# A change to a kernel

A Trainium2 kernel in Tile for eight cores. Each change is traced through the code before it is run; then its result is given, and at the end why.

## The inputs

From the reference program:

~~~python
D_MODEL = 1024
BATCH = 1
SEQ = 1024
DEPTH = 2
N_MIXERS = 2
N_A_LAYERS = (DEPTH + 1) // 2
N_B_LAYERS = DEPTH // 2
HGRN_EXPAND = 128
HGRN_HEADS = D_MODEL // HGRN_EXPAND
HGRN_HEAD_K = HGRN_EXPAND
HGRN_HEAD_V = D_MODEL // HGRN_HEADS
HGRN_CHUNK = 32
CONV_WIDTH = 31
D_FF = 4 * D_MODEL
DEEPNORM_ALPHA = (2.0 * DEPTH) ** 0.25
DEEPNORM_BETA = (8.0 * DEPTH) ** -0.25
LN_EPS = 1e-5
RMS_EPS = 1e-6
GATE_EPS = 1e-6
kernel_name = "hgrn2_conformer_interleaved_deepnorm"
_drawn_inputs = setup_float32
def setup_float32(seed: int = 0) -> dict:
    key = jax.random.key(0)
    ks = jax.random.split(key, 20)
    D, F, K = D_MODEL, D_FF, CONV_WIDTH
    beta = DEEPNORM_BETA
    def nrm(k, shape, scale):
        return jax.random.normal(k, shape, jnp.float32) * scale
    x = nrm(ks[0], (BATCH, SEQ, D), 1.0)
    ln_mix_g = 1.0 + nrm(ks[1], (DEPTH, D), 0.02)
    ln_mix_b = nrm(ks[2], (DEPTH, D), 0.02)
    ln_ffn_g = 1.0 + nrm(ks[3], (DEPTH, D), 0.02)
    ln_ffn_b = nrm(ks[4], (DEPTH, D), 0.02)
    ffn_w1 = nrm(ks[5], (DEPTH, D, F), D ** -0.5 * beta)
    ffn_w2 = nrm(ks[6], (DEPTH, F, D), F ** -0.5 * beta)
    col_scale = jnp.concatenate([jnp.ones((2 * D,), jnp.float32), jnp.full((D,), beta, jnp.float32),
                                 jnp.ones((D,), jnp.float32)])
    a_w_in = nrm(ks[7], (N_A_LAYERS, D, 4 * D), D ** -0.5) * col_scale
    a_lb_logits = nrm(ks[8], (N_A_LAYERS, D), 0.5)
    a_norm_g = 1.0 + nrm(ks[9], (N_A_LAYERS, D), 0.02)
    a_w_out = nrm(ks[10], (N_A_LAYERS, D, D), D ** -0.5 * beta)
    b_w_pw1 = nrm(ks[11], (N_B_LAYERS, D, 2 * D), D ** -0.5)
    b_b_pw1 = nrm(ks[12], (N_B_LAYERS, 2 * D), 0.02)
    b_w_dw = nrm(ks[13], (N_B_LAYERS, K, D), K ** -0.5)
    b_b_dw = nrm(ks[14], (N_B_LAYERS, D), 0.02)
    b_ln_g = 1.0 + nrm(ks[15], (N_B_LAYERS, D), 0.02)
    b_ln_b = nrm(ks[16], (N_B_LAYERS, D), 0.02)
    b_w_pw2 = nrm(ks[17], (N_B_LAYERS, D, D), D ** -0.5 * beta)
    b_b_pw2 = nrm(ks[18], (N_B_LAYERS, D), 0.02)
    return {"x": x, "ln_mix_g": ln_mix_g, "ln_mix_b": ln_mix_b, "ln_ffn_g": ln_ffn_g, "ln_ffn_b": ln_ffn_b,
            "ffn_w1": ffn_w1, "ffn_w2": ffn_w2,
            "a_w_in": a_w_in, "a_lb_logits": a_lb_logits, "a_norm_g": a_norm_g, "a_w_out": a_w_out,
            "b_w_pw1": b_w_pw1, "b_b_pw1": b_b_pw1, "b_w_dw": b_w_dw, "b_b_dw": b_b_dw,
            "b_ln_g": b_ln_g, "b_ln_b": b_ln_b, "b_w_pw2": b_w_pw2, "b_b_pw2": b_b_pw2}
def setup_float32(seed=0):
    import zlib
    import numpy as np
    out = dict(_drawn_inputs(seed))
    spreads = {}
    factors = {'a_norm_g': 8.0,
     'b_b_pw1': 8.0,
     'b_b_dw': 7.133,
     'b_ln_g': 8.0,
     'b_ln_b': 8.0,
     'b_b_pw2': 4.16}
    for name, (base, spread) in spreads.items():
        noise = np.random.default_rng([zlib.crc32(name.encode()), seed]).standard_normal(out[name].shape)
        drawn = base * np.exp(spread * noise) if base else spread * noise
        out[name] = __import__('jax').numpy.asarray(drawn.astype(out[name].dtype))
    for name, factor in factors.items():
        out[name] = (out[name] * factor).astype(out[name].dtype)
    return out
def setup_inputs():
    return {k: jnp.asarray(v).astype(jnp.bfloat16) for k, v in setup_float32(0).items()}
~~~

## The kernel

This version passes the check below.

~~~python
import math
import concourse.bass as bass
from concourse import mybir
from concourse.libnrt import ArmIdentity, get_dma_mask_from_physical
BF = mybir.dt.bfloat16
F32 = mybir.dt.float32
AF = mybir.ActivationFunctionType
ALU = mybir.AluOpType
ET = mybir.EngineType
RG = [list(range(8))]
P = 128
KD = 8
ALPHA = math.sqrt(2.0)
IA = 1.0 / ALPHA
SQA = ALPHA ** -0.5
LN_EPS = 1e-5
LN2 = math.log(2.0)
SH = 22.0 * LN2
def input_shard_spec():
    return {}
def kernel(tc, ins, outs):
    nc = tc.nc
    pid = nc.partition_id()
    with (
        tc.tile_pool(name="const", bufs=1) as cp,
        tc.tile_pool(name="ring", bufs=16) as ring,
        tc.tile_pool(name="keep", bufs=1) as kp,
        tc.tile_pool(name="ps", bufs=8, space=bass.MemoryType.PSUM) as pp,
    ):
        _body(tc, nc, pid, ins, outs, cp, ring, kp, pp)
def _rank_of(phys):
    return ArmIdentity(phys, n=512).logical % 8
def _body(tc, nc, pid, ins, outs, cp, ring, kp, pp):
    def bank(name):
        return pp.tile([P, 512], F32, name=name, tag="b")
    def bank_bf(name, n=8):
        return pp.tile([P, n, P], BF, name=name, tag="b")
    def mm(out, lhsT, rhs, start, stop):
        nc.tensor.matmul(out, lhsT, rhs, start=start, stop=stop)
    act = nc.scalar.activation
    V = nc.vector
    G = nc.gpsimd
    x = ins["x"]
    msch = tc.manual_schedule(engines={ET.PE, ET.Activation, ET.Pool, ET.DVE})
    msch.__enter__()
    hp = tc.tile_pool(name="mix", bufs=1)
    mp = hp.__enter__()
    zero_r = mp.tile([P, 512], BF, name="zero_r")
    G.memset(zero_r[:], 0.0)
    zero_l = cp.tile([P, P], BF, name="zero_l")
    G.memset(zero_l[:], 0.0)
    ident = cp.tile([P, P], BF, name="ident")
    G.memset(ident[:], 0.0)
    G.affine_select(out=ident[:], in_=ident[:], compare_op=ALU.not_equal, fill=1.0, base=0,
                    pattern=[[-1, P]], channel_multiplier=1)
    m8 = mp.tile([P, 64, 8], F32, name="m8")
    G.memset(m8[:], 1.0)
    G.memset(m8[:, :, 0:1], 0.0)
    m16 = mp.tile([P, 4, 16], F32, name="m16")
    G.memset(m16[:], 1.0)
    G.memset(m16[:, :, 0:1], 0.0)
    def cbias(val, name):
        t = cp.tile([P, 1], F32, name=name)
        G.memset(t[:], val)
        return t
    b_rms = cbias(1e-6, "b_rms")
    mhalf = cbias(-0.5, "mhalf")
    b_s = cbias(-SH, "b_s")
    mM = mp.tile([P, 4, 16, 8], BF, name="mM")
    G.memset(mM[:], 2.0 ** 44)
    G.affine_select(out=mM[:], in_=mM[:], compare_op=ALU.is_ge, fill=0.0, base=0,
                    pattern=[[0, 4], [-8, 16], [0, 8]], channel_multiplier=1)
    G.affine_select(out=mM[:], in_=mM[:], compare_op=ALU.is_ge, fill=0.0, base=0,
                    pattern=[[0, 4], [8, 16], [1, 8]], channel_multiplier=-1)
    m1 = mp.tile([P, 4, 8, 2, 8], BF, name="m1")
    G.memset(m1[:], 0.0)
    m1t = mp.tile([P, 4, 8, 8], BF, name="m1t")
    G.memset(m1t[:], 1.0)
    G.affine_select(out=m1t[:], in_=m1t[:], compare_op=ALU.is_ge, fill=0.0, base=0,
                    pattern=[[0, 4], [-16, 8], [0, 8]], channel_multiplier=1)
    G.affine_select(out=m1t[:], in_=m1t[:], compare_op=ALU.is_ge, fill=0.0, base=7,
                    pattern=[[0, 4], [16, 8], [0, 8]], channel_multiplier=-1)
    G.tensor_copy(m1[:, :, :, 1, :], m1t[:])
    meanw = mp.tile([P, P], BF, name="meanw")
    G.memset(meanw[:], 1.0 / 128.0)
    ones = cp.tile([P, P], BF, name="ones")
    G.memset(ones[:], 1.0)
    ones1 = ones[0:1, :]
    identA = cp.tile([P, P], BF, name="identA")
    G.tensor_scalar(identA[:], ident[:], ALPHA, None, op0=ALU.mult)
    id64 = cp.tile([P, 64], BF, name="id64")
    G.tensor_tensor(id64[:], ident[:, 0:64], ident[:, 64:128], op=ALU.add)
    w_in = ins["a_w_in"]
    def load_w(idx, name, eng):
        t = mp.tile([P, KD, P], BF, name=name)
        eng.dma_start(
            out=t[:],
            in_=w_in[0, :, bass.ds(pid * P + idx * 1024, P)].rearrange("(k p) f -> p k f", p=P),
        )
        return t
    xT = mp.tile([P, KD, 1024], BF, name="xT")
    xs = []
    for i in range(4):
        t = mp.tile([P, 1024], BF, name=f"xs{i}")
        nc.scalar.dma_start(out=t[:], in_=x[0, i * P:(i + 1) * P, :])
        xs.append(t)
    wq = load_w(0, "wq", nc.sync)
    wf = load_w(1, "wf", nc.sync)
    for k in range(KD):
        nc.sync.dma_start_transpose(out=xT[:, k, 512:1024], in_=x[0, 512:1024, k * P:(k + 1) * P])
        if k == 5:
            wv = load_w(2, "wv", nc.sync)
    wg = load_w(3, "wg", nc.sync)
    nc.scalar.preload_act_table_set("silu_and_others")
    stream, small, gate = [], [], []
    def wchunk(src, name):
        t = ring.tile([P, src.shape[0] // P, src.shape[1]], BF, name=name, tag="w")
        d = nc.sync.dma_start(out=t[:], in_=src.rearrange("(k p) f -> p k f", p=P))
        lag = 3
        if len(stream) >= lag:
            tc.add_manual_dep(d.ins, stream[-lag].ins.name,
                              mybir.DependencyInfo(mybir.DependencyClass.Sync, mybir.DependencyReason.DATA),
                              reason="few weight loads in flight")
        if len(stream) >= 14 and gate:
            tc.add_manual_dep(d.ins, gate.pop().ins.name,
                              mybir.DependencyInfo(mybir.DependencyClass.Sync, mybir.DependencyReason.DATA),
                              reason="the exchange goes first")
        stream.append(d)
        if small:
            small.pop(0)()
        return t
    def wblock(src, rows_, cols, name):
        return [wchunk(src[rows_ + 512 * i:rows_ + 512 * (i + 1), cols:cols + 512], f"{name}_{i}") for i in range(2)]
    vrows = cp.tile([P, P], BF, name="vrows")
    xo = cp.tile([P, 1024], BF, name="xo")
    wdn = cp.tile([31, 1024], BF, name="wdn")
    bdw = cp.tile([1, 1024], BF, name="bdw")
    bp2 = cp.tile([1, 1024], BF, name="bp2")
    def later(dst, src):
        small.append(lambda: nc.sync.dma_start(out=dst, in_=src))
    kp_rows = lambda name: ins[name].rearrange("l (k p) -> (l k) p", p=P)
    later(vrows[96:97, :], ins["a_norm_g"][:, bass.ds(pid * P, P)])
    for r0, n, name in ((0, 16, "ln_mix_g"), (16, 16, "ln_mix_b"), (32, 16, "ln_ffn_g"), (48, 16, "ln_ffn_b"),
                        (64, 16, "b_b_pw1"), (80, 8, "b_ln_g"), (88, 8, "b_ln_b")):
        later(vrows[r0:r0 + n, :], kp_rows(name))
    later(xo[:], x[0, bass.ds(pid * P, P), :])
    later(wdn[:], ins["b_w_dw"][0, :, :])
    later(bdw[:], ins["b_b_dw"][:, :])
    later(bp2[:], ins["b_b_pw2"][:, :])
    wo = [wblock(ins["a_w_out"][0], 0, n * 512, f"wo{n}") for n in range(2)]
    early = [wblock(ins["ffn_w1"][0], 0, ch * 512, f"w1_{ch}") for ch in range(4)]
    def warm(n, rhs=None):
        wb = bank("warm")
        for i in range(n):
            mm(wb[:], zero_l[:], rhs, True, True)
    def t_(name, shape=(P, 512), dt=BF, h=0):
        return mp.tile(list(shape), dt, name=f"{name}{h}")
    def f32t(name, h, shape=(P, 512)):
        return mp.tile(list(shape), F32, name=f"{name}{h}", tag="f32", bufs=9)
    def proj(pairs):
        pss = [bank(f"{n}{h}") for _, n, h in pairs]
        for k in range(KD):
            for (w, n, h), ps in zip(pairs, pss):
                mm(ps[:], w[:, k, :], xT[:, k, h * 512:(h + 1) * 512], k == 0, k == KD - 1)
        return pss
    def proj_v(h):
        vps = bank(f"vps{h}")
        for c in range(4):
            tok = (4 * h + c) * P
            for k in range(KD):
                mm(vps[:, c * P:(c + 1) * P], xT[:, k, tok:tok + P], wv[:, k, :], k == 0, k == KD - 1)
        return vps
    EA, EB, EMq, EMk, kk, Pm, Dc, lin_ = {}, {}, {}, {}, {}, {}, {}, {}
    sq, gs, Vb = {}, {}, {}
    ffs = {}
    us, lm, cc_, dM, dB, args, lin = {}, {}, {}, {}, {}, {}, {}
    flat = lambda ap: ap.rearrange("p a b -> p (a b)")
    def e_(h, fps):
        us[h] = f32t("e", h)
        act(us[h][:], fps[:], AF.Exp, scale=-1.0)
    def u_(h):
        u = f32t("u", h)
        V.tensor_scalar(u[:], us[h][:], 1.0, 1.0e6, op0=ALU.add, op1=ALU.min)
        us[h] = u
    def lm_(h):
        lm[h] = f32t("lm", h)
        act(lm[h][:], us[h][:], AF.Ln)
    def ff_(h):
        ffs[h] = f32t("ff", h)
        act(ffs[h][:], lm[h][:], AF.Exp, scale=-1.0)
    def kk_(h):
        kk[h] = t_("kk", h=h)
        V.tensor_scalar(kk[h][:], ffs[h][:], -1.0, 1.0, op0=ALU.mult, op1=ALU.add)
    def c_(h):
        c = cc_[h] = f32t("c", h, (P, 64, 8))
        V.tensor_tensor_scan(flat(c[:]), flat(m8[:]), lm[h][:], 0.0, ALU.mult, ALU.add)
    def dM_(h):
        c = cc_[h]
        dM[h] = f32t("dM", h, (P, 64, 8))
        V.tensor_tensor(dM[h][:], c[:], c[:, :, 3:4].broadcast_to([P, 64, 8]), op=ALU.subtract)
    def dB_(h):
        c = cc_[h]
        dB[h] = f32t("dB", h, (P, 64, 8))
        G.tensor_tensor(dB[h][:], c[:], c[:, :, 7:8].broadcast_to([P, 64, 8]), op=ALU.subtract)
    def lin_(h):
        lin[h] = mp.tile([P, 4, 16], F32, name=f"lin{h}")
        V.tensor_tensor_scan(flat(lin[h][:]), flat(m16[:]), cc_[h][:, :, 7], 0.0, ALU.mult, ALU.add)
    def args_(h):
        ar = args[h] = mp.tile([P, 5, 64], F32, name=f"args{h}")
        l64 = flat(lin[h][:])
        lex = ar[:, 3, :]
        G.tensor_tensor(lex, l64, cc_[h][:, :, 7], op=ALU.subtract)
        G.tensor_tensor(ar[:, 4, :].rearrange("p (a b) -> p a b", b=16),
                        lin[h][:, :, 15:16].broadcast_to([P, 4, 16]), lin[h][:], op=ALU.subtract)
        for li, g in enumerate((2, 4, 8)):
            a = ar[:, li, :].rearrange("p (n two g) -> p n two g", two=2, g=g)
            lx = lex.rearrange("p (n two g) -> p n two g", two=2, g=g)
            ln_ = l64.rearrange("p (n two g) -> p n two g", two=2, g=g)
            n = 64 // (2 * g)
            mid_ = lx[:, :, 1, 0:1].broadcast_to([P, n, g])
            G.tensor_tensor(a[:, :, 0, :], mid_, ln_[:, :, 0, :], op=ALU.subtract)
            G.tensor_tensor(a[:, :, 1, :], lx[:, :, 1, :], mid_, op=ALU.subtract)
    def EMk_(h):
        EMk[h] = t_("EMk", h=h)
        act(EMk[h][:], flat(dM[h][:]), AF.Exp, bias=b_s[:])
    def EMq_(h):
        EMq[h] = t_("EMq", h=h)
        act(EMq[h][:], flat(dM[h][:]), AF.Exp, scale=-1.0, bias=b_s[:])
    def EB_(h):
        EB[h] = t_("EB", h=h)
        act(EB[h][:], flat(dB[h][:]), AF.Exp)
    def EA_(h):
        EA[h] = t_("EA", h=h)
        act(EA[h][:], flat(cc_[h][:]), AF.Exp, scale=-1.0)
    def Pm_(h):
        Pm[h] = mp.tile([P, 5, 64], BF, name=f"Pm{h}")
        act(Pm[h][:], args[h][:], AF.Exp, scale=-1.0)
        Dc[h] = mp.tile([P, 4], F32, name=f"Dc{h}")
        act(Dc[h][:], lin[h][:, :, 15], AF.Exp, scale=-1.0)
    qA, qM, kB, kM, kE, qI, lev = {}, {}, {}, {}, {}, {}, {}
    v8 = lambda ap: ap.rearrange("p (a b) -> p a b", b=8)
    def level(h, s, li, eng):
        g = (2, 4, 8)[li]
        src = (kB, qA)[s][h]
        if (h, g) not in lev:
            lev[h, g] = t_(f"lev{g}_", h=h)
        n = 64 // (2 * g)
        r = lambda ap: ap.rearrange("p (n two g w) -> p n two g w", two=2, g=g, w=8)
        pr = Pm[h][:, li, :].rearrange("p (n two g) -> p n two g", two=2, g=g)
        eng.tensor_tensor(r(lev[h, g][:])[:, :, s], r(src[:])[:, :, s],
                          pr[:, :, s, :].unsqueeze(3).broadcast_to([P, n, g, 8]), op=ALU.mult)
    def mul(d, name, h, a, b):
        d[h] = t_(name, h=h)
        V.tensor_tensor(d[h][:], a[h][:], b[h][:], op=ALU.mult)
    def kE_(h):
        kE[h] = t_("kE", h=h)
        V.tensor_tensor(v8(kE[h][:]), v8(kB[h][:]), Pm[h][:, 4, :].unsqueeze(2).broadcast_to([P, 64, 8]), op=ALU.mult)
    def qI_(h):
        qI[h] = t_("qI", h=h)
        G.tensor_tensor(v8(qI[h][:]), v8(qA[h][:]), Pm[h][:, 3, :].unsqueeze(2).broadcast_to([P, 64, 8]), op=ALU.mult)
    kET, sA, sB, sC, ops_ = {}, {}, {}, {}, {}
    send = kp.tile([P, 8, P], BF, name="send")
    st_ = [None]
    pM_, p1_, po_, kv_ = {}, {}, {}, {}
    kps_, p1s, mps_, Sb_ = {}, {}, {}, {}
    def kps(h):
        kps_[h] = bank_bf(f"kps{h}", 4)
        for c in range(4):
            nc.tensor.transpose(kps_[h][:, c, :], kE[h][:, c * P:(c + 1) * P], ident[:])
    def kET_(h):
        kET[h] = t_("kET", (P, 4, P), h=h)
        nc.scalar.copy(kET[h][:], kps_[h][:])
    def diag(h):
        for d, name, a, b in ((pM_, "pM", kM, qM), (p1_, "p1", kB, qA)):
            d[h] = bank(f"{name}{h}")
            for c in range(4):
                cs = slice(c * P, (c + 1) * P)
                mm(d[h][:, cs], a[h][:, cs], b[h][:, cs], True, True)
    def sAB_(h):
        sA[h] = t_("sA", h=h)
        V.tensor_tensor(sA[h][:], pM_[h][:], mM[:].rearrange("p a b c -> p (a b c)"), op=ALU.mult)
        sB[h] = t_("sB", h=h)
        V.tensor_tensor(sB[h][:], p1_[h][:], m1[:].rearrange("p a b c d -> p (a b c d)"), op=ALU.mult)
    def levmm(h):
        po = po_[h] = bank(f"po{h}")
        mm(po[:], zero_l[:], zero_r[:], True, False)
        for g in (8, 4, 2):
            w = 8 * g
            for c in range(4):
                for j in range(P // (2 * w)):
                    b = c * P + j * 2 * w
                    mm(po[2 * w * j:2 * w * j + w, b + w:b + 2 * w], lev[h, g][:, b:b + w],
                       lev[h, g][:, b + w:b + 2 * w], False, False)
        mm(po[:], zero_l[:], zero_r[:], False, True)
    def sC_(h):
        sC[h] = t_("sC", h=h)
        nc.scalar.copy(sC[h][:], po_[h][:])
    def kv(h):
        kv_[h] = bank(f"kv{h}")
        for c in range(4):
            cs = slice(c * P, (c + 1) * P)
            mm(kv_[h][:, cs], kET[h][:, c, :], Vb[h][:, cs], True, True)
    def state(h):
        S = st_[0]
        Sb = Sb_[h] = {}
        for c in range(4):
            cs = slice(c * P, (c + 1) * P)
            if S is not None:
                Sb[c] = mp.tile([P, P], BF, name=f"Sb{h}{c}")
                G.tensor_copy(Sb[c][:], S[:])
            Sn = mp.tile([P, P], F32, name=f"S{h}{c}")
            if S is None:
                V.tensor_copy(Sn[:], kv_[h][:, cs])
            elif not (h == 1 and c == 3):
                V.scalar_tensor_tensor(Sn[:], S[:], Dc[h][:, c:c + 1], kv_[h][:, cs], op0=ALU.mult, op1=ALU.add)
            S = Sn
        st_[0] = S
    def out(h):
        Sb = Sb_[h]
        ops = ops_[h] = bank(f"ops{h}")
        for c in range(4):
            cs = slice(c * P, (c + 1) * P)
            mm(ops[:, cs], Vb[h][:, cs], sA[h][:, cs], True, False)
            mm(ops[:, cs], Vb[h][:, cs], sB[h][:, cs], False, False)
            mm(ops[:, cs], Vb[h][:, cs], sC[h][:, cs], False, c not in Sb)
            if c in Sb:
                mm(ops[:, cs], Sb[c][:], qI[h][:, cs], False, True)
    osq, t1, rr = {}, {}, {}
    def osq_(h):
        osq[h] = t_("osq", h=h)
        act(osq[h][:], ops_[h][:], AF.Square)
    def mean(h):
        mps_[h] = bank(f"mps{h}")
        mm(mps_[h][:], meanw[:], osq[h][:], True, True)
    def t1_(h):
        t1[h] = t_("t1", h=h)
        V.scalar_tensor_tensor(t1[h][:], ops_[h][:], ngh[:], gs[h][:], op0=ALU.mult, op1=ALU.mult)
    def rr_(h):
        rl = f32t("rl", h)
        act(rl[:], mps_[h][:], AF.Ln, bias=b_rms[:])
        rr[h] = t_("rr", h=h)
        act(rr[h][:], rl[:], AF.Exp, scale=-0.5)
    def send_(h):
        d = V.tensor_tensor(send[:, 4 * h:4 * h + 4, :].rearrange("p a b -> p (a b)"), t1[h][:], rr[h][:], op=ALU.mult)
        if h == 1:
            gate.append(d)
    def silu(name, ps, h, dst):
        dst[h] = t_(name, h=h)
        act(dst[h][:], ps[:], AF.Silu)
    def cpV(h, vps):
        Vb[h] = t_("V", h=h)
        nc.scalar.copy(Vb[h][:], vps[:])
    def cpV(h, vps):
        Vb[h] = t_("V", h=h)
        nc.scalar.copy(Vb[h][:], vps[:])
    recv = kp.tile([P, 8, P], BF, name="recv")
    warm(8, zero_r[:])
    for i in range(4):
        pt = bank_bf(f"pt{i}")
        for k in range(KD):
            nc.tensor.transpose(pt[:, k, :], xs[i][:, k * P:(k + 1) * P], ident[:])
        V.tensor_copy(xT[:, :, i * P:(i + 1) * P], pt[:])
    (q0,) = proj([(wq, "q", 0)])
    silu("sq", q0, 0, sq)
    nc.scalar.preload_act_table_set("natural_log_exp_and_others")
    (f0,) = proj([(wf, "f", 0)])
    e_(0, f0)
    u_(0)
    lm_(0)
    c_(0)
    ff_(0)
    dM_(0)
    (f1,) = proj([(wf, "f", 1)])
    e_(1, f1)
    u_(1)
    lm_(1)
    dB_(0)
    lin_(0)
    kk_(0)
    args_(0)
    (q1,) = proj([(wq, "q", 1)])
    v0 = proj_v(0)
    (g0,) = proj([(wg, "g", 0)])
    EMk_(0)
    EMq_(0)
    c_(1)
    EA_(0)
    dM_(1)
    lin_(1)
    dB_(1)
    EB_(0)
    Pm_(0)
    mul(kM, "kM", 0, kk, EMk)
    mul(qM, "qM", 0, sq, EMq)
    mul(kB, "kB", 0, kk, EB)
    mul(qA, "qA", 0, sq, EA)
    cpV(0, v0)
    ff_(1)
    level(0, 0, 0, G)
    level(0, 0, 1, G)
    kE_(0)
    level(0, 1, 0, G)
    level(0, 1, 1, V)
    level(0, 0, 2, V)
    level(0, 1, 2, V)
    args_(1)
    kps(0)
    diag(0)
    EMk_(1)
    EB_(1)
    kET_(0)
    kk_(1)
    EMq_(1)
    EA_(1)
    sAB_(0)
    mul(kM, "kM", 1, kk, EMk)
    mul(kB, "kB", 1, kk, EB)
    qI_(0)
    levmm(0)
    Pm_(1)
    sC_(0)
    kv(0)
    cctx = tc.collective(replica_groups=RG, shared_outs=[recv[:]], sems=1)
    cc = cctx.__enter__()
    state(0)
    (g1,) = proj([(wg, "g", 1)])
    nc.scalar.preload_act_table_set("silu_and_others")
    silu("sq", q1, 1, sq)
    silu("gs", g0, 0, gs)
    silu("gs", g1, 1, gs)
    nc.scalar.preload_act_table_set("natural_log_exp_and_others")
    level(1, 0, 0, G)
    level(1, 0, 1, G)
    kE_(1)
    level(1, 0, 2, V)
    mul(qM, "qM", 1, sq, EMq)
    mul(qA, "qA", 1, sq, EA)
    level(1, 1, 0, G)
    level(1, 1, 1, V)
    level(1, 1, 2, V)
    qI_(1)
    out(0)
    v1 = proj_v(1)
    osq_(0)
    cpV(1, v1)
    kps(1)
    kET_(1)
    diag(1)
    mean(0)
    vps_ = bank_bf("vecps")
    nc.tensor.transpose(vps_[:, 0, 0:97], vrows[0:97, :], ident[0:97, 0:97])
    vec = cp.tile([P, 97], F32, name="vec")
    V.tensor_copy(vec[:], vps_[:, 0, 0:97])
    ngh = cp.tile([P, 1], F32, name="ngh")
    V.tensor_scalar(ngh[:], vec[:, 96:97], IA, None, op0=ALU.mult)
    rr_(0)
    t1_(0)
    sAB_(1)
    levmm(1)
    kv(1)
    sC_(1)
    state(1)
    send_(0)
    out(1)
    osq_(1)
    mean(1)
    t1_(1)
    rr_(1)
    send_(1)
    inc = cc.remote_dma_broadcast_einops(recv[:], send[:], remote_sem=cc.sems[0], rearrange="R P S F -> S P R F")
    cc.wait_inc(cc.sems[0], inc, acquire=[recv[:]])
    cctx.__exit__(None, None, None)
    wb = bank("warm")
    for i in range(10):
        mm(wb[:], zero_l[:], zero_r[:], True, True)
    hp.__exit__(None, None, None)
    msch.__exit__(None, None, None)
    with tc.tile_pool(name="tok", bufs=1) as tp, tc.tile_pool(name="tok2", bufs=2) as tp2, \
            tc.manual_schedule(engines={ET.PE, ET.Activation, ET.Pool, ET.DVE}):
        KORD = (0, 2, 1, 3, 4, 5, 6, 7)
        negones = tp.tile([P, P], BF, name="negones")
        G.memset(negones[:], -1.0)
        eps1 = (LN_EPS, cbias(LN_EPS, "eps1"))
        eps2 = (LN_EPS / 2, cbias(LN_EPS / 2, "eps2"))
        zero_t = tp.tile([P, 512], BF, name="zero_t")
        G.memset(zero_t[:], 0.0)
        def ln_stats(ys, eps, pool, copies):
            st = tp2.tile([P, len(ys), 6], F32, name="st", tag="st")
            yb = {}
            mv = tp2.tile([P, 2], F32, name="mv")
            rstd = tp2.tile([P, 1], F32, name="rstd")
            def copy(ps, lo, hi):
                t = tp2.tile([P, hi - lo], BF, name=f"yb{lo}", tag=f"yb{lo}")
                nc.scalar.copy(t[:], ps[:])
                for k in range(lo // P, hi // P):
                    yb[k] = t[:, k * P - lo:(k + 1) * P - lo]
            for n, y in enumerate(ys):
                V.bn_stats(st[:, n, :], y[0][:])
                if copies:
                    copy(*y)
            V.bn_aggr(mv[:], st[:].rearrange("p a b -> p (a b)"))
            if pool:
                ve = tp2.tile([P, 1], F32, name="ve")
                V.tensor_scalar(ve[:], mv[:, 1:2], eps[0], None, op0=ALU.add)
                G.tensor_tensor(rstd[:], ve[:], mhalf[:], op=ALU.pow)
            else:
                lv = tp2.tile([P, 1], F32, name="lv")
                act(lv[:], mv[:, 1:2], AF.Ln, bias=eps[1][:])
                act(rstd[:], lv[:], AF.Exp, scale=-0.5)
            return mv, rstd, yb
        def ln_apply(ys, eps, evac, pool=False):
            mv, rstd, yb = ln_stats(ys, eps, pool, True)
            warm(5, zero_t[:])
            d1 = tp2.tile([P, P], BF, name="d1")
            V.tensor_scalar(d1[:], ident[:], rstd[:], None, op0=ALU.mult)
            d2 = tp2.tile([P, P], BF, name="d2")
            V.tensor_scalar(d2[:], ident[:], rstd[:], mv[:, 0:1], op0=ALU.mult, op1=ALU.mult)
            pts = []
            for q in range(4):
                pt = pp.tile([P, 2, P], F32, name=f"lnT{q}", tag="b")
                for j in range(2):
                    mm(pt[:, j, :], yb[2 * q + j], d1[:], j == 0, False)
                mm(pt[:], negones[:], d2[:].unsqueeze(1).broadcast_to([P, 2, P]), False, True)
                pts.append(pt)
            for k in KORD:
                evac(k, pts[k // 2][:, k % 2, :])
        def ln_full(ys, eps, goff, boff, name):
            pairs = [tp2.tile([P, 2, P], BF, name=f"xt{k}", tag=f"xt{k}") for k in range(4)]
            tiles = [pairs[k // 2][:, k % 2, :] for k in range(KD)]
            def evac(k, ps):
                g_, b_ = vec[:, goff + k:goff + k + 1], vec[:, boff + k:boff + k + 1]
                if k in (2, 3, 6):
                    act(tiles[k], ps, AF.Identity, scale=g_, bias=b_)
                else:
                    V.tensor_scalar(tiles[k], ps, g_, b_, op0=ALU.mult, op1=ALU.add)
            ln_apply(ys, eps, evac)
            xpairs[name] = pairs
            return lambda k: tiles[k]
        xpairs = {}
        YSPLIT = ((0, 512), (512, 896), (896, 1024))
        def out_proj(lhs, wc, extra, order=None):
            def term(ps, i, lo, hi, last):
                n = lo // 512
                mm(ps[:], lhs(i), wc[n][i // 4][:, i % 4, lo - 512 * n:hi - 512 * n], False, last)
            ys = []
            for lo, hi in YSPLIT:
                ps = pp.tile([P, hi - lo], F32, name=f"y{lo}", tag="b")
                ys.append((ps, lo, hi))
            idx = list(order if order is not None else range(4 * len(wc[0])))
            for grp in ([ys[:2], ys[2:]] if order is not None else [[y] for y in ys]):
                for ps, lo, hi in grp:
                    extra(ps, lo, hi)
                for i in idx:
                    for ps, lo, hi in grp:
                        term(ps, i, lo, hi, i == idx[-1])
            return ys
        def resid(xt, idn):
            def f(ps, lo, hi):
                for j in range((hi - lo) // P):
                    mm(ps[:, j * P:(j + 1) * P], xt(lo // P + j), idn[:], j == 0, False)
            return f
        def up_proj(pss, w, xt, first):
            if first:
                (ps,) = pss
                for k in KORD:
                    for j in range(4):
                        mm(ps[:, j * P:(j + 1) * P], w[k // 4][:, k % 4, j * P:(j + 1) * P], xt(k),
                           k == KORD[0] and j == 0, k == KORD[-1] and j == 3)
                return
            for j in range(4):
                ps, o = pss[j * len(pss) // 4], (j % (4 // len(pss))) * P
                for k in range(KD):
                    mm(ps[:, o:o + P], w[k // 4][:, k % 4, j * P:(j + 1) * P], xt(k), k == 0, k == KD - 1)
        def ffn(layer, xt):
            w1, w2 = ins["ffn_w1"], ins["ffn_w2"]
            hT = []
            for ch in range(8):
                w = early.pop(0) if early else wblock(w1[layer], 0, ch * 512, f"w1_{ch}")
                ps = bank(f"h{ch}")
                up_proj([ps], w, xt, ch == 0)
                r = tp2.tile([P, 512], BF, name="relu")
                act(r[:], ps[:], AF.Relu, scale=SQA)
                hh = tp.tile([P, 512], BF, name=f"hT{ch}", tag=f"hT{ch}")
                V.tensor_tensor(hh[:], r[:], r[:], op=ALU.mult)
                hT.append(hh)
            wc = [sum([wblock(w2[layer], q * 1024, n * 512, f"w2_{n}{q}") for q in range(4)], []) for n in range(2)]
            return out_proj(lambda i: hT[i // 4][:, (i % 4) * P:(i % 4 + 1) * P], wc, resid(xt, ident))
        ys = out_proj(lambda i: recv[:, i, :], wo,
                      lambda ps, lo, hi: mm(ps[:], ident[:], xo[:, lo:hi], True, False))
        x1 = ln_full(ys, eps2, 0, 16, "x1")
        wps_ = bank_bf("wdps")
        for k in range(KD):
            nc.tensor.transpose(wps_[:, k, 0:31], wdn[:, k * P:(k + 1) * P], ident[0:31, 0:31])
        wd = cp.tile([P, KD, 32], BF, name="wd")
        G.memset(wd[:], 0.0)
        V.tensor_copy(wd[:, :, 0:31], wps_[:, :, 0:31])
        dg = []
        for s in range(2):
            o = slice(64 * s, 64 * s + 64)
            w2t = cp.tile([P, KD, 16], BF, name=f"wd{s}")
            for tp_ in range(2):
                d = slice(64 * (s ^ tp_), 64 * (s ^ tp_) + 64)
                V.tensor_copy(w2t[d], wd[o, :, tp_::2])
            dgs = tp.tile([P, KD, 16, 64], BF, name=f"dg{s}")
            dg.append([])
            for t in range(KD):
                d = dgs[:, t]
                eng = V if t in (1, 4, 6) else G
                eng.tensor_tensor(d, w2t[:, t, :].unsqueeze(2).broadcast_to([P, 16, 64]),
                                  id64[:].unsqueeze(1).broadcast_to([P, 16, 64]), op=ALU.mult)
                dg[s].append(d)
        ue, hb, uu = [], [], {}
        for half in range(2):
            for s in range(2):
                uu[half, s] = tp.tile([P, 4, 158], BF, name=f"uu{half}{s}")
                G.memset(uu[half, s][:, :, 157:158], 0.0)
            ue.append(tp.tile([P, 4, P], BF, name=f"ue{half}"))
            t = tp.tile([P, 9, 4, 30], BF, name=f"hb{half}")
            G.memset(t[:, 0], 0.0)
            hb.append(t)
        evs = [tp.tile([P, 8, w], BF, name=f"ev{n}") for n, w in enumerate((256, 256, 512))]
        for ev in evs:
            G.memset(ev[:], 0.0)
        cctx = tc.collective(replica_groups=RG, shared_outs=[hb[0][:], hb[1][:]], sems=2)
        cc = cctx.__enter__()
        ys = ffn(0, x1)
        x2 = ln_full(ys, eps2, 32, 48, "x2")
        nc.scalar.preload_act_table_set("sigmoid_and_others")
        w1p = ins["b_w_pw1"]
        for half in range(2):
            wgt = wblock(w1p[0], 0, 1024 + half * 512, f"wgt{half}")
            pg = bank(f"pg{half}")
            up_proj([pg], wgt, x2, half == 0)
            wa = wblock(w1p[0], 0, half * 512, f"wa{half}")
            pa = [pp.tile([P, 256], F32, name=f"pa{half}{i}", tag="b") for i in range(2)]
            up_proj(pa, wa, x2, False)
            sgs = []
            for j in range(4):
                t = half * 4 + j
                sg = tp2.tile([P, P], BF, name=f"sg{j}")
                act(sg[:], pg[:, j * P:(j + 1) * P], AF.Sigmoid, bias=vec[:, 72 + t:73 + t])
                sgs.append(sg)
            for j in range(4):
                t = half * 4 + j
                V.scalar_tensor_tensor(ue[half][:, j, :], pa[j // 2][:, (j % 2) * P:(j % 2 + 1) * P],
                                       vec[:, 64 + t:65 + t], sgs[j][:], op0=ALU.add, op1=ALU.mult)
            hs = tp.tile([P, 4, 30], BF, name=f"hs{half}")
            V.tensor_copy(hs[:], ue[half][:, :, 98:128])
            for s in range(2):
                o = slice(64 * s, 64 * s + 64)
                d = slice(64 - 64 * s, 128 - 64 * s)
                V.tensor_copy(uu[half, s][o, :, 30:158], ue[half][o])
                V.tensor_copy(uu[half, s][d, :, 29:157], ue[half][o])
            inc = cc.remote_dma_broadcast_einops(hb[half][:, 1:9], hs[:], remote_sem=cc.sems[half],
                                                 repeat="R P a F -> S P R a F")
            cc.wait_inc(cc.sems[half], inc, acquire=[hb[half][:]])
            if True:
                halo = hb[half][:, bass.ds(pid, 1), :, :].rearrange("p o a f -> p (o a) f")
                for s in range(2):
                    o = slice(64 * s, 64 * s + 64)
                    d = slice(64 - 64 * s, 128 - 64 * s)
                    V.tensor_copy(uu[half, s][o, :, 0:30], halo[o])
                    V.tensor_copy(uu[half, s][d, :, 0:29], halo[o, :, 1:30])
        cctx.__exit__(None, None, None)
        nc.scalar.preload_act_table_set("silu_and_others")
        cps = []
        for half in range(2):
            ps = bank(f"conv{half}")
            mm(ps[:], ones1, bdw[:, half * 512:(half + 1) * 512], True, False)
            for j in range(4):
                for s in range(2):
                    for i in range(16):
                        mm(ps[:, j * P + 64 * s:j * P + 64 * s + 64], uu[half, s][:, j, 2 * i:2 * i + P],
                           dg[s][4 * half + j][:, i, :], False, j == 3 and s == 1 and i == 15)
            cps.append(ps)
        cctx = tc.collective(replica_groups=RG, shared_outs=[e[:] for e in evs], sems=3)
        cc = cctx.__enter__()
        sT = [tp.tile([P, P], BF, name=f"sT{k}") for k in range(KD)]
        def evac_s(k, ps):
            act(sT[k][:], ps, AF.Silu, scale=vec[:, 80 + k:81 + k], bias=vec[:, 88 + k:89 + k])
        ln_apply([(cps[0], 0, 512), (cps[1], 512, 1024)], eps1, evac_s, pool=True)
        nc.scalar.preload_act_table_set("natural_log_exp_and_others")
        w2p = ins["b_w_pw2"]
        wp2 = [wblock(w2p[0], 0, n * 512, f"wp2{n}") for n in range(2)]
        def extra(ps, lo, hi):
            resid(x2, identA)(ps, lo, hi)
            mm(ps[:], ones1, bp2[:, lo:hi], False, False)
        ys = out_proj(lambda i: sT[i][:], wp2, extra, order=KORD)
        x3 = ln_full(ys, eps1, 8, 24, "x3")
        gB = tp.tile([P, 1024], BF, name="gB")
        nc.sync.dma_start(out=gB[:], in_=ins["ln_ffn_g"][1, :].partition_broadcast(P))
        bB = tp.tile([P, 1024], BF, name="bB")
        nc.sync.dma_start(out=bB[:], in_=ins["ln_ffn_b"][1, :].partition_broadcast(P))
        ys = ffn(1, x3)
        mv, rstd, _ = ln_stats(ys, eps2, False, False)
        nmr = tp2.tile([P, 1], F32, name="nmr")
        V.scalar_tensor_tensor(nmr[:], mv[:, 0:1], -1.0, rstd[:], op0=ALU.mult, op1=ALU.mult)
        out = outs[0]
        OSPLIT = ((0, 256), (256, 512), (512, 1024))
        o2s = [tp.tile([P, hi - lo], BF, name=f"o2{lo}") for lo, hi in OSPLIT]
        for y, (lo, hi) in ((0, (0, 256)), (0, (256, 512)), (1, (512, 896)), (2, (896, 1024))):
            w, src = hi - lo, ys[y][0][:, lo - YSPLIT[y][0]:hi - YSPLIT[y][0]]
            n = min(lo // 256, 2)
            dst = o2s[n][:, lo - OSPLIT[n][0]:hi - OSPLIT[n][0]]
            o1 = tp2.tile([P, w], F32, name=f"o1{lo}")
            act(o1[:], src, AF.Identity, scale=rstd[:], bias=nmr[:])
            og = tp2.tile([P, w], BF, name=f"og{lo}")
            V.tensor_tensor(og[:], o1[:], gB[:, lo:hi], op=ALU.mult)
            V.tensor_tensor(dst, og[:], bB[:, lo:hi], op=ALU.add)
        def home(arm):
            phys = int(arm) % 128
            chip = phys - phys % 8
            peers = {q: _rank_of(q) for q in range(chip, chip + 8)}
            root = next(q for q in peers if peers[q] == 0)
            masks = {q: get_dma_mask_from_physical(q, root) for q in peers}
            return peers[phys], root, masks[phys], sum(bin(m).count("1") for m in masks.values())
        for n, (lo, hi) in enumerate(OSPLIT):
            for arm in tc.SwitchCoreId([ET.Pool], n=512):
                rank, root, mask, total = home(arm)
                for i in (range(3) if n == 0 else ()):
                    cc.remote_dma(evs[i][:, rank, :], o2s[i][:], remote_sem=cc.sems[i], pid=root % 8,
                                  routing_id=arm.pa.rid, dma_engine_mask=mask)
                if rank == 0:
                    cc.wait_inc(cc.sems[n], total, acquire=[evs[n][:]])
            nc.scalar.dma_start(out=out[0, :, lo:hi].rearrange("(r p) c -> p r c", p=P), in_=evs[n][:])
        cctx.__exit__(None, None, None)
~~~

## The check

Each version is built for the chip and then run in the instruction-level simulator with its race detector on. The run must end, and the outputs must be finite and agree with the reference within bounds. A version can fail by a data race, a semaphore race, a deadlock, NaN or inf, wrong values, a read of memory that it has not written, or a refusal by the build. The simulator fills memory that was never written with NaN and refuses most reads of bytes that still belong to an earlier tile. Tile gives a tile its slot at its first write; tiles of one tag take their slots in the order in which the code first writes them, while other ready work may be reordered; a deadlock over slots is found when the kernel is built.

## Change 1, to the kernel above

~~~diff
--- before.py
+++ after.py
@@ -126,8 +126,9 @@
                               mybir.DependencyInfo(mybir.DependencyClass.Sync, mybir.DependencyReason.DATA),
                               reason="the exchange goes first")
         stream.append(d)
-        if small:
-            small.pop(0)()
+        for f in small[:2]:
+            f()
+        del small[:2]
         return t
     def wblock(src, rows_, cols, name):
         return [wchunk(src[rows_ + 512 * i:rows_ + 512 * (i + 1), cols:cols + 512], f"{name}_{i}") for i in range(2)]
@@ -136,6 +137,7 @@
     wdn = cp.tile([31, 1024], BF, name="wdn")
     bdw = cp.tile([1, 1024], BF, name="bdw")
     bp2 = cp.tile([1, 1024], BF, name="bp2")
+    gbr = cp.tile([1, 2048], BF, name="gbr")
     def later(dst, src):
         small.append(lambda: nc.sync.dma_start(out=dst, in_=src))
     kp_rows = lambda name: ins[name].rearrange("l (k p) -> (l k) p", p=P)
@@ -147,12 +149,15 @@
     later(wdn[:], ins["b_w_dw"][0, :, :])
     later(bdw[:], ins["b_b_dw"][:, :])
     later(bp2[:], ins["b_b_pw2"][:, :])
+    later(gbr[:, 0:1024], ins["ln_ffn_g"][1:2, :])
+    later(gbr[:, 1024:2048], ins["ln_ffn_b"][1:2, :])
     wo = [wblock(ins["a_w_out"][0], 0, n * 512, f"wo{n}") for n in range(2)]
     early = [wblock(ins["ffn_w1"][0], 0, ch * 512, f"w1_{ch}") for ch in range(4)]
     def warm(n, rhs=None):
         wb = bank("warm")
         for i in range(n):
             mm(wb[:], zero_l[:], rhs, True, True)
+        return wb
     def t_(name, shape=(P, 512), dt=BF, h=0):
         return mp.tile(list(shape), dt, name=f"{name}{h}")
     def f32t(name, h, shape=(P, 512)):
@@ -477,6 +482,7 @@
     msch.__exit__(None, None, None)
     with tc.tile_pool(name="tok", bufs=1) as tp, tc.tile_pool(name="tok2", bufs=2) as tp2, \
             tc.manual_schedule(engines={ET.PE, ET.Activation, ET.Pool, ET.DVE}):
+        gB, bcast = tp.tile([P, 2048], BF, name="gB"), []
         KORD = (0, 2, 1, 3, 4, 5, 6, 7)
         negones = tp.tile([P, P], BF, name="negones")
         G.memset(negones[:], -1.0)
@@ -510,7 +516,9 @@
             return mv, rstd, yb
         def ln_apply(ys, eps, evac, pool=False):
             mv, rstd, yb = ln_stats(ys, eps, pool, True)
-            warm(5, zero_t[:])
+            wb = warm(4, zero_t[:])
+            piece = slice(len(bcast) * 512, len(bcast) * 512 + 512)
+            mm(wb[:], ones1, gbr[:, piece], True, True)
             d1 = tp2.tile([P, P], BF, name="d1")
             V.tensor_scalar(d1[:], ident[:], rstd[:], None, op0=ALU.mult)
             d2 = tp2.tile([P, P], BF, name="d2")
@@ -524,6 +532,8 @@
                 pts.append(pt)
             for k in KORD:
                 evac(k, pts[k // 2][:, k % 2, :])
+            bcast.append(gB[:, piece])
+            nc.scalar.copy(bcast[-1], wb[:])
         def ln_full(ys, eps, goff, boff, name):
             pairs = [tp2.tile([P, 2, P], BF, name=f"xt{k}", tag=f"xt{k}") for k in range(4)]
             tiles = [pairs[k // 2][:, k % 2, :] for k in range(KD)]
@@ -687,10 +697,6 @@
             mm(ps[:], ones1, bp2[:, lo:hi], False, False)
         ys = out_proj(lambda i: sT[i][:], wp2, extra, order=KORD)
         x3 = ln_full(ys, eps1, 8, 24, "x3")
-        gB = tp.tile([P, 1024], BF, name="gB")
-        nc.sync.dma_start(out=gB[:], in_=ins["ln_ffn_g"][1, :].partition_broadcast(P))
-        bB = tp.tile([P, 1024], BF, name="bB")
-        nc.sync.dma_start(out=bB[:], in_=ins["ln_ffn_b"][1, :].partition_broadcast(P))
         ys = ffn(1, x3)
         mv, rstd, _ = ln_stats(ys, eps2, False, False)
         nmr = tp2.tile([P, 1], F32, name="nmr")
@@ -706,7 +712,7 @@
             act(o1[:], src, AF.Identity, scale=rstd[:], bias=nmr[:])
             og = tp2.tile([P, w], BF, name=f"og{lo}")
             V.tensor_tensor(og[:], o1[:], gB[:, lo:hi], op=ALU.mult)
-            V.tensor_tensor(dst, og[:], bB[:, lo:hi], op=ALU.add)
+            V.tensor_tensor(dst, og[:], gB[:, 1024 + lo:1024 + hi], op=ALU.add)
         def home(arm):
             phys = int(arm) % 128
             chip = phys - phys % 8
~~~

### Trace

1. Hunks in order.
 - `wchunk`: `small` now gives up to two queued loads per chunk instead of one.
 - `gbr`: a new [1, 2048] BF tile in the const pool.
 - Two `later` calls load `ln_ffn_g[1:2]` and `ln_ffn_b[1:2]` into its halves.
 - `warm` returns its bank.
 - `gB` becomes one [P, 2048] tile at the head of the tok pool, with the list `bcast`.
 - `ln_apply` runs four dummy matmuls, then one K=1 matmul of `ones1` by a 512-column piece of `gbr`. After the evacuations, ACT copies the bank into `gB`.
 - Two broadcast DMAs and `bB` go away. The last add reads `gB[:, 1024 + lo:1024 + hi]`.

2. Do all queued loads still go out? The list holds 1 (norm) + 7 (vector rows) + 4 (`xo`, `wdn`, `bdw`, `bp2`) + 2 = 14 entries. The first `wblock` calls are `wo` with 4 chunks and `early` with 8, which makes 12 chunks. Chunk 1 runs entries 0 and 1; chunk 4 runs 6 and 7; chunk 7 runs 12 and 13, the `gbr` halves. Chunks 8 to 12 find an empty slice, and `del small[:2]` on an empty list is harmless. Each lambda holds its own `dst` and `src` as arguments of `later`. The old rate of one per chunk would have left two entries for chunks 13 and 14, one of them behind `gate`; two per chunk removes that matter.

3. Are the new DMAs well formed? `ins["ln_ffn_g"][1:2, :]` is [1, 1024] and `gbr[:, 0:1024]` is [1, 1024], both BF, so there is no cast on the sync queue. The second half is columns 1024 to 2047. The two writes are disjoint. The small loads carry no manual dependency, and weight loads still append only `d` to `stream`, so `stream[-lag]` and the count of 14 keep their meaning.

4. How many times does `ln_apply` run, and which piece does each take? The calls are x1, x2, the convolution norm and x3. The last norm calls `ln_stats` alone. `len(bcast)` is 0, 1, 2, 3 at the four entries, and it grows only at the end of each call, after `piece` was computed. The pieces are 0:512, 512:1024, 1024:1536 and 1536:2048. All 2048 columns of `gB` are written, and no fifth call would slice past the end.

5. Is the matmul legal? `ones1` is `ones[0:1, :]`, stationary [1, 128]; the moving operand is [1, 512] on partition 0; the output is [128, 512] fp32, one 2 KiB bank. This fits the Trainium skill's bound of one bank and 512 columns per matmul. The contraction over one row of ones puts `gbr[0, c]` on every partition.

6. Could the dummy matmuls leave something in the bank? They write zeros with start true. The fifth also has start true, and the Trainium skill's PSUM page says such a matmul clears the bits of its zero region and overwrites. All five are on TensorE, whose matmuls complete in program order. The piece arrives alone, with no earlier sum added.

7. Is the first read of `gbr` ordered after its DMA? Tile records the write to `gbr` and gives the x1 matmul a wait on it. The DMA is issued with chunk 7, before any code that reads it, and depends on nothing later than a weight load. Loads in chunks 1 to 7 wait only on earlier loads, so the wait can be met.

8. PSUM slots: does holding `wb` through the evacuations run out of the 8 banks of tag "b"? In x1, `ys` has 3 tiles, `wb` is the fourth, and `pts` adds 4: exactly 8. The fourth `lnT` tile therefore fits even if no `ys` bank is free. By then the `ys` readers, `bn_stats` and the ACT copies, come before `d1` in any case. Earlier tiles, such as `h0` to `h7` before x2, have been read by `act(... Relu ...)` ahead of the `w2` products that need them. For the convolution norm it is 2 + 1 + 4 = 7, and x3 is again 8.

9. Could a later PE tile wait for `wb` while its ACT copy waits for that tile? After x1 the PE stream goes to `wdps`, then `h0`. The copy `nc.scalar.copy(bcast[-1], wb[:])` sits right after the evacuations on ACT. It needs the fifth matmul, and the ACT evacuations before it need `vec` and `pts`, whose inputs are `yb`, `d1`, `d2` and `negones`. None of these needs a later bank. After the convolution norm `out_proj` takes 3 banks while 5 may be held (`wb` and 4 `pts`), which is 8 again. No cycle forms.

10. Is there a bank conflict? `wb` is a separate tile from `pts`, and two live tiles never share a bank. PE writes and the ACT read of the same tile are ordered by Tile. No other engine reads `wb`.

11. ACT tables: the copy runs under the exp/ln set for x1, x2 and x3 and under the silu set for the convolution norm. The Trainium skill's table-set section lists copy among the cheap functions in every set. The later `preload_act_table_set` calls stay behind it in ACT order.

12. Values: `gbr` is BF, 1.0 times it is exact in fp32, and the copy back to BF loses nothing. Columns 0:1024 hold the layer-1 gain and 1024:2048 the bias. For the four trips of the last loop the bias slices are 1024:1280, 1280:1536, 1536:1920 and 1920:2048, each matching the gain columns `lo:hi`.

13. Order at the end: the last piece is copied in x3, before `ffn(1, x3)`. VectorE reads `gB` afterwards, and Tile adds the ACT-to-DVE wait. The removed DMAs had no other waiter.

14. Space: `gbr` adds 4096 bytes per partition to const; `gB` plus `bB` were already 4096 in tok. A rough sum of the mix phase is const 15 KiB, ring 64, keep 4, mix 114, about 197 KiB of roughly 208. The tok phase uses about 103 KiB in place of mix. The margin exceeds 5 KiB. `gB` may land on former mix bytes; it is first written in x1, and Tile orders the slot after its earlier users.

15. Weighing: the riskiest access is the long-lived `wb` bank, with the count at exactly 8. It is closed by the copy depending on nothing past `evac`. The piece arithmetic, the load queue and the operands also hold. The forecast is that the version will pass.

Verdict before the run: it passes the check (chance of passing: 92 in 100).

### Result

The version passed the check.

## Why change 1 passed

A near version read memory that it had not written, or went out of bounds:

~~~text
concourse.bass_interp.WorkerFailure: Worker process crashed during simulation: 1 (exit code 1), 2 (exit code 1), 3 (exit code 1), 4 (exit code 1), 5 (exit code 1), 6 (exit code 1), 7 (exit code 1), 8 (exit code 1)
Worker 1 raised RuntimeError: Attempt to read data for sbuf tensor gbr_189 (id: 35) accessed memory that's uninitialized
(The other workers' errors are in this exception's `raised`, and on stderr.)
~~~

From that version to this one:

~~~diff
--- before.py
+++ after.py
@@ -127,6 +127,7 @@
                               reason="the exchange goes first")
         stream.append(d)
-        if small:
-            small.pop(0)()
+        for f in small[:2]:
+            f()
+        del small[:2]
         return t
     def wblock(src, rows_, cols, name):
@@ -517,6 +518,6 @@
             mv, rstd, yb = ln_stats(ys, eps, pool, True)
             wb = warm(4, zero_t[:])
-            q = len(bcast)
-            mm(wb[:], ones1, gbr[:, q * 512:(q + 1) * 512], True, True)
+            piece = slice(len(bcast) * 512, len(bcast) * 512 + 512)
+            mm(wb[:], ones1, gbr[:, piece], True, True)
             d1 = tp2.tile([P, P], BF, name="d1")
             V.tensor_scalar(d1[:], ident[:], rstd[:], None, op0=ALU.mult)
@@ -532,5 +533,5 @@
             for k in KORD:
                 evac(k, pts[k // 2][:, k % 2, :])
-            bcast.append(gB[:, q * 512:(q + 1) * 512])
+            bcast.append(gB[:, piece])
             nc.scalar.copy(bcast[-1], wb[:])
         def ln_full(ys, eps, goff, boff, name):
~~~

The weak place is the first read of `gbr`, in the `ln_apply` that makes `x1`. Its writers are closures in `small`, issued only when `wchunk` is called. The queue holds 1 + 7 + 4 + 2 = 14 entries, and the two `gbr` halves are last. Before `x1` only `wo` (4 chunks) and `early` (8 chunks) call `wchunk`: 12 chunks.

In the near version `if small: small.pop(0)()` issues one entry per chunk, so 12 leave, ending with `bp2`. The `gbr` loads would go out with chunks 13 and 14, inside `ffn(0, x1)`, after `mm(wb[:], ones1, gbr[:, ...], True, True)` of `x1` in code. Tile orders a read only after writes already traced, so nothing made that matmul wait, and the simulator reported `gbr_189` "uninitialized". The message names the tensor but not the instruction; by code order this matmul is the only read of `gbr` traced ahead of its loads, since the other three `ln_apply` calls come after chunk 14.

Here `for f in small[:2]` with `del small[:2]` empties the queue at chunk 7, so both halves are written in code before the read, and Tile adds the wait. The `piece` lines compute the same slices as the `q` lines. The rule comes from the code order together with Tile's tracking; the message confirms the unwritten read.

On a chip. No chip run of this version is shown, and a pass in the simulator leaves that open.

The trace in hindsight. The forecast was right. Steps 2 and 7 decided it: 14 entries, drained by chunk 7, "before any code that reads it".

Step 2 is right that the old rate leaves two entries for chunks 13 and 14, but false in putting "one of them behind `gate`". The gate test, `len(stream) >= 14`, runs before `stream.append(d)`, so it first holds at chunk 15, and its dependency is on the weight load `d`, not on a small load. The real harm of the old rate is that both loads follow the `x1` read, which the step did not state.

Step 15 ranked `wb` riskiest, while the near run broke on `gbr`. The pass settles, for the build and the simulator, the doubts about 8 banks, a slot cycle and space. No step rested on left-out lines; the space total of step 14 was a rough sum.

To carry over. When a load is added to a queue of closures that other calls drain, count the entries against the drain calls made before its first reader in code order, since Tile can only order a read after a write already traced.
